# A change to a kernel

A Trainium2 kernel in Tile. Each change is traced through the code before it is run; then its result is given, and at the end why.

## The inputs

From the reference program:

~~~python
D_MODEL = 1024
BATCH = 1
SEQ = 512
DEPTH = 2
MEM_LEN = 256
HEAD_DIM = D_MODEL // 16
N_RET_HEADS = 8
N_ATT_HEADS = 8
RET_WIDTH = N_RET_HEADS * HEAD_DIM
ATT_WIDTH = N_ATT_HEADS * HEAD_DIM
MIX_WIDTH = RET_WIDTH + ATT_WIDTH
IN_WIDTH = 4 * RET_WIDTH + 3 * ATT_WIDTH
RET_CHUNK = 128
DILATED_PATTERNS = ((128, 1), (512, 4), (2048, 16))
ATT_BLOCK = 64
N_MEM_HEADS = 4
MEM_HEAD_DIM = D_MODEL // N_MEM_HEADS
PEER_HEADS = 8
PEER_N_KEYS = 128
PEER_N_EXPERTS = PEER_N_KEYS * PEER_N_KEYS
PEER_TOPK = 16
PEER_QUERY_DIM = 256
PEER_HALF = PEER_QUERY_DIM // 2
PEER_TOKEN_BLOCK = 128
RMS_EPS = 1e-6
NEG_INF = -1e30
kernel_name = 'hybrid_retention_dilated_peer_encoder'
_drawn_inputs = setup_inputs
def setup_inputs(seed: int = 0) -> dict:
    key = jax.random.key(seed)
    ks = jax.random.split(key, 20)
    f32 = jnp.float32
    def normal(k, shape, scale):
        return jax.random.normal(k, shape, f32) * scale
    def gain(k, shape):
        return 1.0 + 0.05 * jax.random.normal(k, shape, f32)
    base_logit = jnp.log(2.0 ** (5.0 + jnp.arange(N_RET_HEADS, dtype=f32)) - 1.0)
    return {
        'x': normal(ks[0], (BATCH, SEQ, D_MODEL), 1.0),
        'mem': normal(ks[1], (BATCH, MEM_LEN, D_MODEL), 1.0),
        'norm_mix': gain(ks[2], (DEPTH, D_MODEL)),
        'w_in': normal(ks[3], (DEPTH, D_MODEL, IN_WIDTH), D_MODEL ** -0.5),
        'ret_decay_logit': base_logit[None, None, :] + 0.1 * jax.random.normal(ks[4], (DEPTH, 2, N_RET_HEADS), f32),
        'ret_norm_gain': gain(ks[5], (DEPTH, RET_WIDTH)),
        'att_norm_gain': gain(ks[6], (DEPTH, ATT_WIDTH)),
        'w_out': normal(ks[7], (DEPTH, MIX_WIDTH, D_MODEL), MIX_WIDTH ** -0.5),
        'norm_mem': gain(ks[8], (DEPTH, D_MODEL)),
        'norm_mem_kv': gain(ks[9], (DEPTH, D_MODEL)),
        'w_mem_q': normal(ks[10], (DEPTH, D_MODEL, D_MODEL), D_MODEL ** -0.5),
        'w_mem_kv': normal(ks[11], (DEPTH, D_MODEL, 2 * D_MODEL), D_MODEL ** -0.5),
        'w_mem_o': normal(ks[12], (DEPTH, D_MODEL, D_MODEL), D_MODEL ** -0.5),
        'norm_ffn': gain(ks[13], (DEPTH, D_MODEL)),
        'peer_w_query': normal(ks[14], (DEPTH, D_MODEL, PEER_HEADS * PEER_QUERY_DIM), D_MODEL ** -0.5),
        'peer_sub_keys': normal(ks[15], (DEPTH, 2, PEER_N_KEYS, PEER_HALF), PEER_HALF ** -0.5),
        'peer_expert_down': normal(ks[16], (DEPTH, PEER_N_EXPERTS, D_MODEL), D_MODEL ** -0.5),
        'peer_expert_up': normal(ks[17], (DEPTH, PEER_N_EXPERTS, D_MODEL), (PEER_HEADS * PEER_TOPK) ** -0.5),
        'norm_final': gain(ks[18], (D_MODEL,)),
    }
def setup_inputs(seed=0):
    import zlib
    import numpy as np
    out = dict(_drawn_inputs(seed))
    spreads = {}
    factors = {'norm_mem': 8.0, 'norm_mem_kv': 5.764, 'norm_ffn': 4.888}
    for name, (base, spread) in spreads.items():
        noise = np.random.default_rng([zlib.crc32(name.encode()), seed]).standard_normal(out[name].shape)
        drawn = base * np.exp(spread * noise) if base else spread * noise
        out[name] = __import__('jax').numpy.asarray(drawn.astype(out[name].dtype))
    for name, factor in factors.items():
        out[name] = (out[name] * factor).astype(out[name].dtype)
    return out
~~~

## The kernel

This version passes the check below. Parts that the changes do not touch are left out, as marked.

~~~python
import math
from contextlib import ExitStack
import concourse.bass as bass
import concourse.tile as tile
from concourse import mybir
from concourse._compat import with_exitstack
F32 = mybir.dt.float32
F32R = mybir.dt.float32r
BF = mybir.dt.bfloat16
F16 = mybir.dt.float16
I32 = mybir.dt.int32
U32 = mybir.dt.uint32
U16 = mybir.dt.uint16
AF = mybir.ActivationFunctionType
OP = mybir.AluOpType
AX = mybir.AxisListType.X
PSUM = bass.MemoryType.PSUM
DRAM = bass.MemoryType.DRAM
D = 1024
S = 512
L = 2
NB = 4
KT = 8
MEM = 256
NK = 128
NE = NK * NK
SLOTS = 128
HD = 64
EPS = 1e-6
WREL = 896
SIZES = [16, 8, 5, 4, 3, 2, 2, 2]
NCAND = 50
GSC = 4096.0
ND = 384
TB = 16
OB = 8
GI = 8
QB = 3
CB = 10
LAG = 24
EMIT = (2,)
TCK = {"schedule_with_timeline_sim": True}
RB = 3
CA = 3
A4 = 3
B2 = 3
WR = 4
KH = 7
AH = 5
NOW = 1
FP = ((0, 1, 0), (1, 1, 1))
GA = 1
GSTEP = 2
SIDE = 262
class Kernel:
    def __init__(self, ctx, tc, a, out):
        self.ctx, self.tc, self.nc, self.a, self.out = ctx, tc, tc.nc, a, out
    def pool(self, st, name, bufs=1, space=None, side=None):
        kw = {"reuse_waits": "tile"} if space is None else {"space": space}
        if side:
            kw["side"] = side
        return st.enter_context(self.tc.tile_pool(name=name, bufs=bufs, **kw))
    def bcast_rows(self, dst, src, offset, n):
        ap = bass.AP(tensor=src.tensor, offset=src.offset + offset, ap=[[0, 128], [1, n]])
        self.nc.sync.dma_start(dst, ap)
    def rstd(self, pool, ss, n, width):
        nc = self.nc
        v = pool.tile([128, width], F32, name="rs_v", bufs=2)
        nc.vector.tensor_scalar(v, ss, 1.0 / n, EPS, op0=OP.mult, op1=OP.add)
        yi = pool.tile([128, width], I32, name="rs_y", bufs=2)
# ... lines 71 to 73 left out
        b = pool.tile([128, width], F32, name="rs_b", bufs=2)
        for _ in range(3):
# ... lines 76 to 79 left out
    def norm_rows(self, pool, xs, gain, keep=None, tag=("nr_h", 2)):
        nc = self.nc
        for i, x in enumerate(xs):
            h = (keep or {}).get(i)
            if h is None:
                h = pool.tile([128, D], F32, name=tag[0], bufs=tag[1])
            ss = pool.tile([128, 1], F32, name="nr_ss", bufs=2)
            nc.scalar.activation(h, x, AF.Square, accum_out=ss)
            r = self.rstd(pool, ss, D, 1)
            nc.vector.scalar_tensor_tensor(h, x, r, gain, op0=OP.mult, op1=OP.mult)
            yield i, h
    def split(self, hi, lo, src):
        self.nc.scalar.activation(hi, src, AF.Copy)
        self.nc.vector.tensor_sub(lo, src, hi)
    def to_T(self, h, out, col, out2=None, col2=0):
        nc = self.nc
        for g in range(2):
            pt = self.ps.tile([128, 4, 128], F32, name="t", bufs=2)
            for k in range(4):
                kk = 4 * g + k
                nc.tensor.transpose(pt[:, k, :], h[:, kk * 128:(kk + 1) * 128], self.ident)
            self.parts(out, (slice(4 * g, 4 * g + 4), slice(col, col + 128)), pt)
            if out2:
                self.parts(out2, (slice(4 * g, 4 * g + 4), slice(col2, col2 + 128)), pt)
    def parts(self, out, at, src):
        o = [t[:, at[0], at[1]] for t in out]
        if len(o) == 2:
            self.split(*o, src)
        else:
            self.nc.scalar.activation(o[0], src, AF.Copy)
    def wload(self, src):
        raw = self.wp.tile([128, D], F32, name="w_raw", bufs=WR)
        self.nc.sync.dma_start(raw if len(src.shape) == 2 else raw.rearrange("p (a b) -> p a b", a=src.shape[1]), src)
        return raw
    def wsplit(self, src, pool=None):
        raw = self.wload(src)
        hi = (pool or self.wp).tile([128, D], F32R, name="w_hi", bufs=2 if pool else 3)
        lo = (pool or self.wp).tile([128, D], F32R, name="w_lo", bufs=2 if pool else 3)
        self.split(hi, lo, raw)
        return hi, lo
    def weights(self, w, c0, full):
        for g in range(2):
            src = w[g * 512:(g + 1) * 512, c0:c0 + 256].rearrange("(k p) c -> p k c", p=128)
            parts = (self.wload(src),) if full else self.wsplit(src)
            yield [t.rearrange("p (k c) -> p k c", k=4) for t in parts]
    def proj_T(self, *args):
        for _ in self.proj_T_steps(*args):
            pass
    def proj_N(self, *args):
        for _ in self.proj_N_steps(*args):
            pass
    def proj_T_steps(self, w, c0, ncols, hT, T, evac):
        nc = self.nc
        pairs = ((0, 0), (0, 1), (1, 0)) if len(hT) == 2 else ((0, 0),)
        for u in range(ncols // 256):
            wt = list(self.weights(w, c0 + u * 256, len(hT) == 1))
            for s in range(2):
                ps = self.ps.tile([128, 512], F32, name="pj", bufs=2)
# ... lines 138 to 143 left out
    def proj_N_steps(self, w, c0, ncols, hT, blocks, evac):
        nc = self.nc
        pairs = ((0, 0), (0, 1), (1, 0)) if len(hT) == 2 else ((0, 0),)
        for u in range(ncols // 256):
            wt = list(self.weights(w, c0 + u * 256, len(hT) == 1))
            for i in range(blocks):
                ps = self.ps.tile([128, 512], F32, name="pj", bufs=2)
# ... lines 151 to 157 left out
    def setup(self):
# ... lines 159 to 162 left out
        self.ps = self.pool(self.ctx, "psum", space=PSUM)
        self.ident = c.tile([128, 128], F32, name="ident")
        self.iota_r = c.tile([128, NK, OB], F16, name="iota_r")
        self.iota_c = c.tile([128, NCAND, 16], F16, name="iota_c")
        with ExitStack() as st:
            t = self.pool(st, "setup", side="right")
            jp = t.tile([128, 128], I32, name="jp", bufs=2)
            nc.gpsimd.iota(jp, pattern=[[1, 128]], base=0, channel_multiplier=-1)
            nc.vector.tensor_scalar(self.ident, jp, 0.0, None, op0=OP.is_equal)
            jp = t.tile([128, 128], I32, name="jp", bufs=2)
            nc.gpsimd.iota(jp, pattern=[[1, 128]], base=0, channel_multiplier=0)
            iota = t.tile([128, 128], F32, name="iota")
# ... lines 175 to 178 left out
        for b in range(NB):
            t = self.xpool.tile([128, D], F32, name=f"x{b}")
            nc.sync.dma_start(t, a["x"][0, b * 128:(b + 1) * 128, :])
            self.x.append(t)
    def log_gamma(self, pool, l):
        nc = self.nc
        z = pool.tile([128, 16], F32, name="lg_z")
        self.bcast_rows(z, self.a["ret_decay_logit"], l * 16, 16)
        n = pool.tile([128, 16], F32, name="lg_n")
        nc.vector.tensor_scalar(n, z, -1.0, None, op0=OP.mult)
        nc.vector.tensor_tensor(n, z, n, op=OP.min)
        e = pool.tile([128, 16], F32, name="lg_e")
        nc.scalar.activation(e, n, AF.Exp)
        s = pool.tile([128, 16], F32, name="lg_s")
# ... lines 193 to 195 left out
        s2 = pool.tile([128, 16], F32, name="lg_s2")
        nc.vector.tensor_mul(s2, s, s)
        p = pool.tile([128, 16], F32, name="lg_p")
# ... lines 199 to 203 left out
        lg = pool.tile([128, 16], F32, name="lg")
        nc.vector.scalar_tensor_tensor(lg, z, 0.0, p, op0=OP.min, op1=OP.add)
        return lg
    def q_stack(self, sb, p, scale):
        nc = self.nc
        q = sb.tile([128, 2, S], F32R, name="Q", bufs=QB)
        lo = sb.tile([128, S], F32R, name="qlo", bufs=2)
        for j in range(2):
            r = slice(64 * j, 64 * j + 64)
            nc.scalar.activation(q[r, j, :], p[r, :], AF.Copy, scale=scale)
            nc.vector.scalar_tensor_tensor(lo[r, :], p[r, :], scale, q[r, j, :], op0=OP.mult, op1=OP.subtract)
            o = slice(64 - 64 * j, 128 - 64 * j)
            nc.scalar.dma_start(q[o, j, :].bitcast(F32), lo[r, :].bitcast(F32))
        return q
    def k_stack(self, sb, p, scale):
        nc = self.nc
        hi = sb.tile([128, 2, S], F32R, name="K1", bufs=QB)
        lo = sb.tile([128, 2, S], F32R, name="K2", bufs=QB)
        for j in range(2):
            r = slice(64 * j, 64 * j + 64)
            o = slice(64 - 64 * j, 128 - 64 * j)
            nc.scalar.activation(hi[r, j, :], p[r, :], AF.Copy, scale=scale)
            nc.scalar.dma_start(hi[o, j, :].bitcast(F32), hi[r, j, :].bitcast(F32))
            nc.vector.scalar_tensor_tensor(lo[r, j, :], p[r, :], scale, hi[r, j, :], op0=OP.mult, op1=OP.subtract)
            nc.scalar.dma_start(lo[o, j, :].bitcast(F32), lo[r, j, :].bitcast(F32))
        return hi, lo
    def heads(self, sb, w, cq, ck, hT, sq, sk):
        for u in range(2):
            qs, ks = [], []
            self.proj_T(w, cq + u * 256, 256, hT, S, lambda ct, p: qs.append(self.q_stack(sb, p, sq)))
            self.proj_T(w, ck + u * 256, 256, hT, S, lambda ct, p: ks.append(self.k_stack(sb, p, sk)))
            for c in range(2):
                for j in range(2):
                    yield 4 * u + 2 * c + j, qs[c][:, j, :], [k[:, j, :] for k in ks[c]]
    def norm_heads(self, sb, cat, gain, g, silu=None):
# ... lines 239 to 241 left out
        sq = sb.tile([128, NB, 256], F32, name="nr_h", bufs=2)
        nc.scalar.activation(sq, v, AF.Square)
        ss = sb.tile([128, 16], F32, name="hss", bufs=2)
# ... lines 245 to 251 left out
    def mix(self, l, kvp):
        nc, a, ps = self.nc, self.a, self.ps
        with ExitStack() as st:
# ... lines 255 to 258 left out
            relp = ea.tile([128, WREL], F16, name="relp")
            nc.sync.dma_start(relp, a["relpos"])
            reln = ea.tile([128, WREL], F16, name="reln")
            nc.sync.dma_start(reln, a["relneg"])
            gain = sb.tile([128, D], F32, name="gain")
            self.bcast_rows(gain, a["norm_mix"], l * D, D)
            hT = (sb.tile([128, KT, S], F32R, name="T_hi"), sb.tile([128, KT, S], F32R, name="T_lo"))
# ... lines 266 to 268 left out
            def N_out(c0, silu=False):
                t = ea.tile([128, NB, 512], F32, name="rv", bufs=2)
                def evac(i, c, p):
                    o = t[:, i, c:c + 256]
                    if silu:
                        nc.scalar.activation(o, p, AF.Exp, scale=-1.0)
                        nc.vector.tensor_scalar(o, o, 1.0, None, op0=OP.add)
                        nc.vector.reciprocal(o, o)
                        nc.vector.tensor_mul(o, p, o)
                    else:
                        nc.scalar.activation(o, p, AF.Copy)
# ... lines 280 to 282 left out
            cat = sb.tile([128, NB, D], F32, name="cat")
            for h, q, ks in self.heads(ea, w, 0, 512, hT, 1.0, HD ** -0.5):
                dm = ea.tile([128, WREL], F32, name="dm", bufs=2)
# ... lines 286 to 289 left out
                for kb in range(NB):
                    s = ps.tile([128, 512], F32, name="s", bufs=2)
                    for i in range(2):
                        nc.tensor.matmul(s, ks[i][:, kb * 128:(kb + 1) * 128], q, start=(i == 0), stop=(i == 1))
                    pt = ea.tile([128, 512], F32, name="pt", bufs=5)
# ... lines 295 to 297 left out
                po = ps.tile([128, NB, HD], F32, name="og"[h % 2])
# ... lines 299 to 303 left out
            gcat = sb.tile([128, D], F32, name="gain")
# ... lines 305 to 310 left out
            den = sb.tile([128, 8, NB], F32, name="den")
            rden = sb.tile([128, 8, NB], F32, name="rden")
            for h, q, ks in self.heads(ea, w, 2048, 2560, hT, HD ** -0.5, 1.0):
                if h == KH:
                    kT = self.mem_norm(l, sb)
                bias = ea.tile([128, WREL], F32, name="dm", bufs=2)
                nc.sync.dma_start(bias, a["att_bias"][h])
                po = ps.tile([128, NB, HD], F32, name="og"[h % 2])
                for qb in range(NB):
                    s = ps.tile([128, 512], F32, name="s", bufs=2)
                    for i in range(2):
                        nc.tensor.matmul(s, q[:, qb * 128:(qb + 1) * 128], ks[i], start=(i == 0), stop=(i == 1))
                    p = ea.tile([128, 512], F32, name="p", bufs=3)
                    m = ea.tile([128, 2], F32, name="m", bufs=4)
# ... lines 325 to 328 left out
                    tp = ps.tile([128, 4, 128], F32, name="t", bufs=2)
                    for kb in range(NB):
                        nc.tensor.transpose(tp[:, kb, :], p[:, kb * 128:(kb + 1) * 128], self.ident)
                    pt = ea.tile([128, 4, 128], F32, name="pt", bufs=5)
# ... lines 333 to 349 left out
            cT = (cp.tile([128, KT, S], F32R, name="C_hi"), cp.tile([128, KT, S], F32R, name="C_lo"))
            for k in range(KT):
                pt = ps.tile([128, NB, 128], F32, name="t", bufs=2)
# ... lines 353 to 355 left out
            def ev_x(i, c, p):
                nc.vector.tensor_add(self.x[i][:, c:c + 256], p, self.x[i][:, c:c + 256])
# ... lines 358 to 361 left out
    def mem_norm(self, l, sb):
        nc, a = self.nc, self.a
        kT = sb.tile([128, KT, S], F32R, name="T_hi")
        kT = (kT[:, :, :MEM], kT[:, :, MEM:])
        t = sb.tile([128, 4, D], F32, name="T_lo")
        self.bcast_rows(t[:, 3, :], a["norm_mem_kv"], l * D, D)
        for i in range(2):
            x = t[:, i, :]
            nc.sync.dma_start(x, a["mem"][0, i * 128:(i + 1) * 128, :])
            ss = sb.tile([128, 1], F32, name="nr_ss", bufs=2)
# ... lines 372 to 376 left out
    def mem_kv(self, l, lp, hT):
        nc, a = self.nc, self.a
        self.mk = lp.tile([128, KT, MEM], F32, name="mk")
        self.mv = lp.tile([128, 2, D], F32, name="mv")
        def ev_k(ct, p):
            nc.scalar.activation(self.mk[:, ct, :], p, AF.Copy, scale=256 ** -0.5)
        self.proj_T(a["w_mem_kv"][l], 0, D, hT, MEM, ev_k)
        yield
        def ev_v(i, c, p):
            nc.scalar.activation(self.mv[:, i, c:c + 256], p, AF.Copy)
        self.proj_N(a["w_mem_kv"][l], D, D, hT, 2, ev_v)
    def tail(self, l, pair, sb, gp, lp):
        nc, a, ps = self.nc, self.a, self.ps
        xs = self.x[2 * pair:2 * pair + 2]
        gain = sb.tile([128, D], F32, name="a4", bufs=A4)
        self.bcast_rows(gain, a["norm_mem"], l * D, D)
        def operand(full, name):
            if full:
                return sb.tile([128, KT, 256], F32, name=name),
            return sb.tile([128, KT, 256], F32R, name="P_hi"), sb.tile([128, KT, 256], F32R, name="P_lo")
        hT = operand(FP[pair][0], "P_lo")
# ... lines 398 to 400 left out
        qT = gp.tile([128, KT, 256], F32, name="mq", bufs=2)
        def ev_q(ct, p):
            nc.scalar.activation(qT[:, ct, :], p, AF.Copy)
        yield from self.proj_T_steps(a["w_mem_q"][l], 0, D, hT, 256, ev_q)
        oT = operand(FP[pair][1], "P_hi")
        for hh in range(2):
            pT = sb.tile([128, 2, 2, 256], F32, name="a4", bufs=A4)
            for b in range(2):
                s = ps.tile([128, 2, 256], F32, name="s", bufs=2)
# ... lines 410 to 414 left out
                m = sb.tile([128, 8], F32, name="mm", bufs=4)
                nc.vector.reduce_max(m[:, 0:2], s, axis=AX)
                nc.vector.tensor_scalar(m[:, 2:4], m[:, 0:2], -1.0, None, op0=OP.mult)
                p = sb.tile([128, 2, 256], F32, name="b2", bufs=B2)
# ... lines 419 to 424 left out
                tp = ps.tile([128, 4, 128], F32, name="t", bufs=2)
# ... lines 426 to 429 left out
            for j in range(2):
                hd = 2 * hh + j
                po = ps.tile([128, 2, 256], F32, name="o", bufs=1)
# ... lines 433 to 439 left out
        def ev_x(i, c, p):
            nc.vector.tensor_add(xs[i][:, c:c + 256], p, xs[i][:, c:c + 256])
        yield from self.proj_N_steps(a["w_mem_o"][l], 0, D, oT, 2, ev_x)
        gain = sb.tile([128, D], F32, name="a4", bufs=A4)
        self.bcast_rows(gain, a["norm_ffn"], l * D, D)
        d = 2 * pair * 128
        inner = d + 256 <= ND
        hT = [t[:, :, d:d + 256] for t in self.hT] if inner else operand(FP[pair][2], "P_lo")
        keep = {}
        for i in range(2):
            b = 2 * pair + i
            if b * 128 >= ND:
                keep[i] = self.hn[b] = lp.tile([128, D], F32, name=f"hn{b}")
        for i, h in self.norm_rows(sb, xs, gain, keep, ("a4", A4)):
            b = 2 * pair + i
            self.to_T(h, hT, i * 128, self.hT if b * 128 < ND and not inner else None, b * 128)
        yield
        R = [Route(self, l, 2 * pair + i, gp, lp) for i in range(2)]
        self.routes += R
        q2 = {}
        def ev_p(ct, p):
            hd, c = divmod(ct, 2)
            if c == 0:
                q2[0] = sb.tile([128, 2, 256], F32, name="b2", bufs=B2)
# ... lines 464 to 466 left out
            for i in range(2):
                sc = ps.tile([128, 2, 128], F32, name="s", bufs=2)
# ... lines 469 to 471 left out
                wk = sb.tile([128, 2, 128], F32, name="b2", bufs=B2)
# ... lines 473 to 475 left out
    def top16(self, v, idx, src, wk):
        nc = self.nc
        nc.vector.max(v[:, 0:8], src)
        nc.vector.max_index(idx[:, 0:8], v[:, 0:8], src)
        nc.vector.match_replace(wk, v[:, 0:8], src, -3e38)
        nc.vector.max(v[:, 8:16], wk)
        nc.vector.max_index(idx[:, 8:16], v[:, 8:16], wk)
    def sparse(self, b, r, gp, lp):
        nc, a = self.nc, self.a
        ei = r.ei
        act = lp.tile([128, SLOTS], F32, name=f"act{b}")
        c = lp.tile([128, SLOTS], F32, name=f"cf{b}")
        def gather(tab, j):
            t = gp.tile([128, D], F32, name="row", bufs=RB)
            nc.gpsimd.indirect_dma_start(out=t, out_offset=None, in_=tab,
                                         in_offset=bass.IndirectOffsetOnAxis(ap=ei[:, j:j + 1], axis=0))
            return t
        for j in range(SLOTS):
            t = gather(a["expert_down"], j)
            nc.vector.scalar_tensor_tensor(t, t, 1.0, self.hn[b], op0=OP.mult, op1=OP.mult, accum_out=act[:, j:j + 1])
            yield
        nc.scalar.activation(c, act, AF.Gelu_apprx_tanh)
        nc.vector.tensor_mul(c, c, r.g)
        for j in range(SLOTS):
            t = gather(a["expert_up"], j)
            nc.vector.scalar_tensor_tensor(self.x[b], t, c[:, j:j + 1], self.x[b], op0=OP.mult, op1=OP.add)
            yield
    def dense(self, l, sb, ap, gates, late_pool, side):
        nc, a, ps = self.nc, self.a, self.ps
        nb = ND // 128
        banks = ["s", "s", "t", "t", "o", "g", "pj", "pj"]
        acc = [[ps.tile([128, 512], F32, name=banks[2 * b + h], bufs=banks.count(banks[2 * b + h])) for h in range(2)]
               for b in range(2)]
        spare = banks[2 * nb:]
        hi, lo = self.hT
        gview = self.Gd.rearrange("n p i t -> p n i t")
        started = set()
        def load_gates(pool, i1, b0, b1, name, bufs):
            n = 128 // TB
            gt = pool.tile([128, (b1 - b0) * n, GI, TB], F32, name=name, bufs=bufs)
            nc.sync.dma_start(gt, gview[:, b0 * n:b1 * n, i1:i1 + GI, :])
            return gt
        def down(i1):
            dh, dl = (t.rearrange("p (k e) -> p k e", k=KT) for t in self.wsplit(a["down_T"][l, i1]))
            bank = spare[i1 % len(spare)]
            pa = ps.tile([128, 512], F32, name=bank, bufs=banks.count(bank))
            for k in range(KT):
                nc.tensor.matmul(pa[:, :ND], dh[:, k, :], hi[:, k, :], start=(k == 0), stop=False)
                nc.tensor.matmul(pa[:, :ND], dh[:, k, :], lo[:, k, :], start=False, stop=False)
                nc.tensor.matmul(pa[:, :ND], dl[:, k, :], hi[:, k, :], start=False, stop=(k == KT - 1))
            return pa
        def gelu(pool, pa, b0, b1, name, bufs):
            c = pool.tile([128, (b1 - b0) * 128], F32, name=name, bufs=bufs)
            nc.scalar.activation(c, pa[:, b0 * 128:b1 * 128], AF.Gelu_apprx_tanh)
            return c
        def gated(c, gt, i1):
            nc.vector.tensor_mul(c.rearrange("p (n t) -> p n t", t=TB), c.rearrange("p (n t) -> p n t", t=TB),
                                 gt[:, :, i1 % GI, :])
            ch = sb.tile([128, ND], F32R, name="ch", bufs=2)
            cl = sb.tile([128, ND], F32R, name="cl", bufs=2)
            n = c.shape[1]
            self.split(ch[:, :n], cl[:, :n], c)
            return ch, cl
        def up_table(i1):
            return self.wsplit(a["expert_up"][l * NE + i1 * NK:l * NE + (i1 + 1) * NK, :], pool=sb)
        def up(cc, uu, b0, b1, last):
            for b in range(b0, b1):
                s = slice((b - b0) * 128, (b - b0 + 1) * 128)
                for x, y in ((0, 0), (0, 1), (1, 0)):
                    for h in range(2):
                        nc.tensor.matmul(acc[b][h], cc[x][:, s], uu[y][:, h * 512:(h + 1) * 512],
                                         start=(b, h) not in started, stop=last and x == 1)
                        started.add((b, h))
        late, owed = {}, 0.0
        for i1 in range(LAG):
            if i1 % GI == 0:
                ga = load_gates(sb, i1, 0, NOW, "gta", GA)
            pa = down(i1)
            c = gelu(ap, pa, 0, NOW, "ca", CA)
            late[i1] = gelu(ap if i1 < AH else sb, pa, NOW, nb, "cb", AH if i1 < AH else LAG - AH)
            uu = up_table(i1)
            up(gated(c, ga, i1), uu, 0, NOW, False)
            take(gates, GSTEP)
        take(gates, 1000)
        lt, rest = late_pool()
        side = side(lt)
        acc.append([ps.tile([128, 512], F32, name=banks[2 * nb - 2 + h], bufs=banks.count(banks[2 * nb - 2 + h]))
                    for h in range(2)])
        gt = None
        for i1 in range(LAG, NK):
            if i1 % GI == 0:
                gt = load_gates(lt, i1, 0, nb, "gt", 2)
            pa = down(i1)
            c = gelu(lt, pa, 0, nb, "c", 3)
            uu = up_table(i1)
            up(gated(c, gt, i1), uu, 0, nb, i1 == NK - 1)
            n = i1 - LAG - 4
            if 0 <= n < LAG:
                if n % GI == 0:
                    gb = load_gates(lt, n, NOW, nb, "gtb", 1)
                uu = up_table(n)
                up(gated(late[n], gb, n), uu, NOW, nb, False)
            owed += SIDE / (NK - LAG)
            take(side, int(owed))
            owed -= int(owed)
        take(side, 1000)
        for b in range(nb):
            xb = self.x[b]
            for h in range(2):
                nc.vector.tensor_add(xb[:, h * 512:(h + 1) * 512], acc[b][h], xb[:, h * 512:(h + 1) * 512])
    def layer(self, l):
        nc, a = self.nc, self.a
        with ExitStack() as lst:
            st = lst.enter_context(ExitStack())
            self.mix(l, st)
            lp = self.pool(lst, "layer", side="right")
            dp = self.pool(lst, "gdram", space=DRAM)
            self.hn, self.routes = {}, []
            self.Gd = dp.tile([ND // TB, 128, NK, TB], F32, name="Gd")
            self.hT = (lp.tile([128, KT, ND], F32R, name="hT_hi"), lp.tile([128, KT, ND], F32R, name="hT_lo"))
            self.keysT = lp.tile([128, 2, NK], F32, name="keysT")
            nc.sync.dma_start(self.keysT, a["keys_T"][l].rearrange("c d k -> d c k"))
            ap = self.pool(lst, "ahead", side="right")
            gst = lst.enter_context(ExitStack())
            gp = self.pool(gst, "gates", side="right")
            with st:
                sb = self.pool(st, "tail")
                t0, t1 = (self.tail(l, pair, sb, gp, lp) for pair in range(2))
                for t, n in ((t0, 11), (t1, 1), (t0, 1), (t1, 4), (t0, 1000)):
                    take(t, n)
                side = chain(*[r.choose() for r in self.routes[:NOW]])
                for n, _ in enumerate(t1):
                    take(side, EMIT[n] if n < len(EMIT) else EMIT[-1])
                take(side, 1000)
            gates = chain(*[r.choose() for r in self.routes[NOW:] if r.b * 128 < ND])
            def late_pool():
                gst.close()
                return self.pool(lst, "dense2"), 0
            def sparse(sb):
                for r in self.routes:
                    if r.b * 128 >= ND:
                        r.sb = sb
                        yield from r.half(0)
                        yield from r.half(1)
                        r.rows(lp)
                        yield from self.sparse(r.b, r, sb, lp)
            self.dense(l, self.pool(lst, "dense"), ap, gates, late_pool, sparse)
    def final(self):
        nc, a = self.nc, self.a
        with ExitStack() as st:
            sb = self.pool(st, "fin")
            gain = sb.tile([128, D], F32, name="gain")
            self.bcast_rows(gain, a["norm_final"], 0, D)
            for b, h in self.norm_rows(sb, self.x, gain):
                nc.sync.dma_start(self.out[0, b * 128:(b + 1) * 128, :], h)
class Route:
    def __init__(self, k, l, b, sb, lp):
        self.k, self.l, self.b, self.sb = k, l, b, sb
        i = b % 2
        if b * 128 >= ND:
            i, sb = b, lp
        self.sv = sb.tile([128, 8, 2, 16], F32, name=f"sv{i}")
        self.si = sb.tile([128, 8, 2, 16], U32, name=f"si{i}")
        self.ef = sb.tile([128, SLOTS], F32, name=f"ef{i}")
        self.g = lp.tile([128, SLOTS], F32, name=f"g{b}")
    def half(self, hf):
        nc, sb = self.k.nc, self.sb
        hs = slice(4 * hf, 4 * hf + 4)
        sv, si = self.sv[:, hs], self.si[:, hs]
        sif = sb.tile([128, 4, 2, 16], F32, name="sif", bufs=2)
        nc.vector.tensor_copy(sif, si)
        cand = sb.tile([128, 4, NCAND], F32, name="cand")
        cande = sb.tile([128, 4, NCAND], F32, name="cande")
        o = 0
        for r, n in enumerate(SIZES):
            nc.vector.tensor_add(cand[:, :, o:o + n], sv[:, :, 0, r:r + 1].to_broadcast([128, 4, n]), sv[:, :, 1, 0:n])
            nc.vector.scalar_tensor_tensor(cande[:, :, o:o + n], sif[:, :, 0, r:r + 1].to_broadcast([128, 4, n]),
                                           float(NK), sif[:, :, 1, 0:n], op0=OP.mult, op1=OP.add)
            o += n
        nc.vector.tensor_add(cand[:, :, o:o + 8], sv[:, :, 0, 8:16], sv[:, :, 1, 0:1].to_broadcast([128, 4, 8]))
        nc.vector.scalar_tensor_tensor(cande[:, :, o:o + 8], sif[:, :, 0, 8:16], float(NK),
                                       sif[:, :, 1, 0:1].to_broadcast([128, 4, 8]), op0=OP.mult, op1=OP.add)
        best = sb.tile([128, 4, 16], F32, name="best", bufs=2)
        pos = sb.tile([128, 4, 16], U32, name="pos", bufs=2)
        for h in range(4):
            wk = sb.tile([128, NCAND], F32, name="wkc")
            self.k.top16(best[:, h, :], pos[:, h, :], cand[:, h, :], wk)
        posf = sb.tile([128, 4, 16], F16, name="posf", bufs=2)
        nc.vector.tensor_copy(posf, pos)
        for h in range(0, 4, 2):
            wide = sb.tile([128, 2, NCAND, 16], U16, name="wide")
            nc.scalar.activation(wide, cande[:, h:h + 2, :, None].to_broadcast([128, 2, NCAND, 16]), AF.Copy)
            pick = sb.tile([128, 2, NCAND, 16], U16, name="pick")
            nc.vector.tensor_tensor(pick, self.k.iota_c[:, None].to_broadcast([128, 2, NCAND, 16]),
                                    posf[:, h:h + 2, None, :].to_broadcast([128, 2, NCAND, 16]), op=OP.is_equal)
            nc.vector.tensor_mul(pick, pick, wide)
            n = NCAND
            while n > 2:
                m = n // 2
                nc.vector.tensor_add(pick[:, :, 0:m], pick[:, :, 0:m], pick[:, :, n - m:n])
                n -= m
            yield
            o = (4 * hf + h) * 16
            nc.vector.tensor_add(self.ef[:, o:o + 32].rearrange("p (h j) -> p h j", j=16), pick[:, :, 0], pick[:, :, 1])
        gd = sb.tile([128, 4, 16], F32, name="gd", bufs=2)
        nc.vector.tensor_sub(gd, best, best[:, :, 0:1].to_broadcast([128, 4, 16]))
        nc.scalar.activation(gd, gd, AF.Exp)
        gs = sb.tile([128, 4], F32, name="gs", bufs=2)
        nc.vector.reduce_sum(gs, gd, axis=AX)
        nc.vector.reciprocal(gs, gs)
        nc.vector.tensor_mul(self.g[:, hf * 64:hf * 64 + 64].rearrange("p (h k) -> p h k", k=16), gd,
                             gs[:, :, None].to_broadcast([128, 4, 16]))
    def choose(self):
        yield from self.half(0)
        yield from self.half(1)
        yield from self.gates()
    def rows(self, lp):
        self.ei = lp.tile([128, SLOTS], I32, name=f"ei{self.b}")
        self.k.nc.vector.tensor_scalar(self.ei, self.ef, float(self.l * NE), None, op0=OP.add)
    def gates(self):
        k, nc, sb, ps = self.k, self.k.nc, self.sb, self.k.ps
        tp = ps.tile([128, 4, 128], F32, name="o", bufs=1)
        nc.tensor.transpose(tp[:, 0, :], self.ef, k.ident)
        nc.tensor.transpose(tp[:, 1, :], self.g, k.ident)
        ei = sb.tile([128, SLOTS], I32, name="gi_e")
        nc.vector.tensor_copy(ei, tp[:, 0, :])
        ii = sb.tile([128, 3, SLOTS], I32, name="gi_i")
# ... lines 703 to 705 left out
        iT = sb.tile([128, 3, 128], F16, name="gi_T")
        nc.vector.tensor_copy(iT, ii)
        gg = sb.tile([128, 2, 128], F16, name="gi_g")
        nc.scalar.activation(gg[:, 0, :], tp[:, 1, :], AF.Copy, scale=GSC)
        nc.vector.scalar_tensor_tensor(gg[:, 1, :], tp[:, 1, :], GSC, gg[:, 0, :], op0=OP.mult, op1=OP.subtract)
        def same(j, n, name):
            t = sb.tile([128, n, 128], F16, name=name)
            v = [128, n, 128 // OB, OB]
            nc.vector.tensor_tensor(t.rearrange("p n (a b) -> p n a b", b=OB),
                                    k.iota_r[:, 0:n, None, :].to_broadcast(v),
                                    iT[:, j, None, :].rearrange("p n (a b) -> p n a b", b=OB).to_broadcast(v),
                                    op=OP.is_equal)
            return t
        low, high = same(1, 16, "gi_v"), [None, same(2, 8, "gi_u")]
        high[0] = sb.tile([128, 8, 128], F16, name="gi_w")
# ... lines 721 to 723 left out
        for tb in range(128 // TB):
            stage = sb.tile([128, NK, TB], F32, name="mq", bufs=2)
            for ob in range(TB // OB):
                ts = slice(tb * TB + ob * OB, tb * TB + ob * OB + OB)
                oh = [sb.tile([128, NK, OB], F16, name=f"oh{j}", bufs=2) for j in range(3)]
# ... lines 729 to 734 left out
                for q in range(OB // 4):
                    pg = ps.tile([128, 4, 128], F32, name="go"[q % 2], bufs=1)
# ... lines 737 to 744 left out
            yield
def take(it, n):
    for _ in range(n):
        if next(it, it) is it:
            return
def chain(*its):
    for it in its:
        yield from it
@with_exitstack
def peer_encoder(ctx, tc, a, out):
    k = Kernel(ctx, tc, a, out)
    k.setup()
    for l in range(L):
        k.layer(l)
    k.final()
def _constants(np):
    p = np.arange(128)[:, None]
    rel = np.arange(WREL)[None, :] - 384 - p
    d = np.abs(rel)
    count = (d <= 64).astype(np.float64)
    count += (d % 4 == 0) & (d <= 256)
    count += (d % 16 == 0)
    logc = np.where(count > 0, np.log(np.maximum(count, 1.0)), -1e30)
    slopes = 2.0 ** -(np.arange(8) + 1.0)
    bias = np.where(count[None] > 0, logc[None] - slopes[:, None, None] * d[None], -1e30)
    return {"relpos": np.maximum(rel, 0).astype(np.float16), "relneg": np.maximum(-rel, 0).astype(np.float16),
            "att_bias": bias.astype(np.float32)}
def _arrays(np, inputs):
    t = {k: np.ascontiguousarray(v) for k, v in inputs.items()}
    down, up, keys = t.pop("peer_expert_down"), t.pop("peer_expert_up"), t.pop("peer_sub_keys")
    t["keys_T"] = np.ascontiguousarray(keys.transpose(0, 1, 3, 2))
    t["expert_down"] = down.reshape(L * NE, D)
    t["expert_up"] = up.reshape(L * NE, D)
    t["down_T"] = np.ascontiguousarray(down.reshape(L, NK, NK, KT, 128).transpose(0, 1, 4, 3, 2))
    t.update(_constants(np))
    return t
def kernel(**inputs):
# ... lines 782 to 786 left out
    aps = {k: nc.dram_tensor(f"in_{k}", v.shape, mybir.dt.from_np(v.dtype), kind="ExternalInput").ap()
           for k, v in arrays.items()}
    out = nc.dram_tensor("out_0", (1, S, D), F32, kind="ExternalOutput").ap()
# ... lines 790 to 794 left out
~~~

## The check

Each version is built for the chip and then run in the instruction-level simulator with its race detector on. The run must end, and the outputs must be finite and agree with the reference within bounds. A version can fail by a data race, a semaphore race, a deadlock, NaN or inf, wrong values, a read of memory that it has not written, or a refusal by the build. The simulator fills memory that was never written with NaN and refuses most reads of bytes that still belong to an earlier tile. Tile gives a tile its slot at its first write; tiles of one tag take their slots in the order in which the code first writes them, while other ready work may be reordered; a deadlock over slots is found when the kernel is built.

## Change 1, to the kernel above

~~~diff
--- before.py
+++ after.py
@@ -38,17 +38,21 @@
 QB = 3
 CB = 10
 LAG = 24
-EMIT = (2,)
+LAG0 = 16
+EMIT = (3,) * 8
 TCK = {"schedule_with_timeline_sim": True}
 RB = 3
-CA = 3
+CA = 6
+ORDER = "0" * 11 + "10" + "1111" + "0" * 8 + "1" * 7
+DP = (0, 0, 0, 0, 1, 1, 1, 1)
+BANKS = ("s", "s"), ("t", "t"), ("o", "g")
 A4 = 3
 B2 = 3
 WR = 4
 KH = 7
 AH = 5
 NOW = 1
-FP = ((0, 1, 0), (1, 1, 1))
+FP = ((0, 0, 0), (0, 1, 1))
 GA = 1
 GSTEP = 2
 SIDE = 262
@@ -385,8 +389,9 @@
         def ev_v(i, c, p):
             nc.scalar.activation(self.mv[:, i, c:c + 256], p, AF.Copy)
         self.proj_N(a["w_mem_kv"][l], D, D, hT, 2, ev_v)
-    def tail(self, l, pair, sb, gp, lp):
+    def tail(self, l, pair, pools, gp, lp):
         nc, a, ps = self.nc, self.a, self.ps
+        sb = pools["tail"]
         xs = self.x[2 * pair:2 * pair + 2]
         gain = sb.tile([128, D], F32, name="a4", bufs=A4)
         self.bcast_rows(gain, a["norm_mem"], l * D, D)
@@ -444,7 +449,10 @@
         self.bcast_rows(gain, a["norm_ffn"], l * D, D)
         d = 2 * pair * 128
         inner = d + 256 <= ND
-        hT = [t[:, :, d:d + 256] for t in self.hT] if inner else operand(FP[pair][2], "P_lo")
+        if inner:
+            hT = [t[:, :, d:d + 256] for t in self.hT]
+        else:
+            hT = pools["hq"].tile([128, KT, 256], F32, name="hq"),
         keep = {}
         for i in range(2):
             b = 2 * pair + i
@@ -454,6 +462,7 @@
             b = 2 * pair + i
             self.to_T(h, hT, i * 128, self.hT if b * 128 < ND and not inner else None, b * 128)
         yield
+        sb = pools["tail"]
         R = [Route(self, l, 2 * pair + i, gp, lp) for i in range(2)]
         self.routes += R
         q2 = {}
@@ -500,89 +509,6 @@
             t = gather(a["expert_up"], j)
             nc.vector.scalar_tensor_tensor(self.x[b], t, c[:, j:j + 1], self.x[b], op0=OP.mult, op1=OP.add)
             yield
-    def dense(self, l, sb, ap, gates, late_pool, side):
-        nc, a, ps = self.nc, self.a, self.ps
-        nb = ND // 128
-        banks = ["s", "s", "t", "t", "o", "g", "pj", "pj"]
-        acc = [[ps.tile([128, 512], F32, name=banks[2 * b + h], bufs=banks.count(banks[2 * b + h])) for h in range(2)]
-               for b in range(2)]
-        spare = banks[2 * nb:]
-        hi, lo = self.hT
-        gview = self.Gd.rearrange("n p i t -> p n i t")
-        started = set()
-        def load_gates(pool, i1, b0, b1, name, bufs):
-            n = 128 // TB
-            gt = pool.tile([128, (b1 - b0) * n, GI, TB], F32, name=name, bufs=bufs)
-            nc.sync.dma_start(gt, gview[:, b0 * n:b1 * n, i1:i1 + GI, :])
-            return gt
-        def down(i1):
-            dh, dl = (t.rearrange("p (k e) -> p k e", k=KT) for t in self.wsplit(a["down_T"][l, i1]))
-            bank = spare[i1 % len(spare)]
-            pa = ps.tile([128, 512], F32, name=bank, bufs=banks.count(bank))
-            for k in range(KT):
-                nc.tensor.matmul(pa[:, :ND], dh[:, k, :], hi[:, k, :], start=(k == 0), stop=False)
-                nc.tensor.matmul(pa[:, :ND], dh[:, k, :], lo[:, k, :], start=False, stop=False)
-                nc.tensor.matmul(pa[:, :ND], dl[:, k, :], hi[:, k, :], start=False, stop=(k == KT - 1))
-            return pa
-        def gelu(pool, pa, b0, b1, name, bufs):
-            c = pool.tile([128, (b1 - b0) * 128], F32, name=name, bufs=bufs)
-            nc.scalar.activation(c, pa[:, b0 * 128:b1 * 128], AF.Gelu_apprx_tanh)
-            return c
-        def gated(c, gt, i1):
-            nc.vector.tensor_mul(c.rearrange("p (n t) -> p n t", t=TB), c.rearrange("p (n t) -> p n t", t=TB),
-                                 gt[:, :, i1 % GI, :])
-            ch = sb.tile([128, ND], F32R, name="ch", bufs=2)
-            cl = sb.tile([128, ND], F32R, name="cl", bufs=2)
-            n = c.shape[1]
-            self.split(ch[:, :n], cl[:, :n], c)
-            return ch, cl
-        def up_table(i1):
-            return self.wsplit(a["expert_up"][l * NE + i1 * NK:l * NE + (i1 + 1) * NK, :], pool=sb)
-        def up(cc, uu, b0, b1, last):
-            for b in range(b0, b1):
-                s = slice((b - b0) * 128, (b - b0 + 1) * 128)
-                for x, y in ((0, 0), (0, 1), (1, 0)):
-                    for h in range(2):
-                        nc.tensor.matmul(acc[b][h], cc[x][:, s], uu[y][:, h * 512:(h + 1) * 512],
-                                         start=(b, h) not in started, stop=last and x == 1)
-                        started.add((b, h))
-        late, owed = {}, 0.0
-        for i1 in range(LAG):
-            if i1 % GI == 0:
-                ga = load_gates(sb, i1, 0, NOW, "gta", GA)
-            pa = down(i1)
-            c = gelu(ap, pa, 0, NOW, "ca", CA)
-            late[i1] = gelu(ap if i1 < AH else sb, pa, NOW, nb, "cb", AH if i1 < AH else LAG - AH)
-            uu = up_table(i1)
-            up(gated(c, ga, i1), uu, 0, NOW, False)
-            take(gates, GSTEP)
-        take(gates, 1000)
-        lt, rest = late_pool()
-        side = side(lt)
-        acc.append([ps.tile([128, 512], F32, name=banks[2 * nb - 2 + h], bufs=banks.count(banks[2 * nb - 2 + h]))
-                    for h in range(2)])
-        gt = None
-        for i1 in range(LAG, NK):
-            if i1 % GI == 0:
-                gt = load_gates(lt, i1, 0, nb, "gt", 2)
-            pa = down(i1)
-            c = gelu(lt, pa, 0, nb, "c", 3)
-            uu = up_table(i1)
-            up(gated(c, gt, i1), uu, 0, nb, i1 == NK - 1)
-            n = i1 - LAG - 4
-            if 0 <= n < LAG:
-                if n % GI == 0:
-                    gb = load_gates(lt, n, NOW, nb, "gtb", 1)
-                uu = up_table(n)
-                up(gated(late[n], gb, n), uu, NOW, nb, False)
-            owed += SIDE / (NK - LAG)
-            take(side, int(owed))
-            owed -= int(owed)
-        take(side, 1000)
-        for b in range(nb):
-            xb = self.x[b]
-            for h in range(2):
-                nc.vector.tensor_add(xb[:, h * 512:(h + 1) * 512], acc[b][h], xb[:, h * 512:(h + 1) * 512])
     def layer(self, l):
         nc, a = self.nc, self.a
         with ExitStack() as lst:
@@ -595,31 +521,38 @@
             self.hT = (lp.tile([128, KT, ND], F32R, name="hT_hi"), lp.tile([128, KT, ND], F32R, name="hT_lo"))
             self.keysT = lp.tile([128, 2, NK], F32, name="keysT")
             nc.sync.dma_start(self.keysT, a["keys_T"][l].rearrange("c d k -> d c k"))
-            ap = self.pool(lst, "ahead", side="right")
             gst = lst.enter_context(ExitStack())
             gp = self.pool(gst, "gates", side="right")
-            with st:
-                sb = self.pool(st, "tail")
-                t0, t1 = (self.tail(l, pair, sb, gp, lp) for pair in range(2))
-                for t, n in ((t0, 11), (t1, 1), (t0, 1), (t1, 4), (t0, 1000)):
-                    take(t, n)
-                side = chain(*[r.choose() for r in self.routes[:NOW]])
-                for n, _ in enumerate(t1):
-                    take(side, EMIT[n] if n < len(EMIT) else EMIT[-1])
-                take(side, 1000)
-            gates = chain(*[r.choose() for r in self.routes[NOW:] if r.b * 128 < ND])
-            def late_pool():
-                gst.close()
-                return self.pool(lst, "dense2"), 0
-            def sparse(sb):
+            pst = lst.enter_context(ExitStack())
+            hq = self.pool(pst, "hq", side="right")
+            pools = {"tail": self.pool(st, "tail"), "hq": hq}
+            t0, t1 = (self.tail(l, pair, pools, gp, lp) for pair in range(2))
+            for t in ORDER:
+                take((t0, t1)[int(t)], 1)
+            st.close()
+            dense = Dense(self, l, self.pool(lst, "dense"))
+            pools["tail"] = self.pool(pst, "peer")
+            side = chain(*[r.choose() for r in self.routes])
+            for n in range(8):
+                take(t1, 1)
+                dense.ahead(DP[n])
+                take(side, EMIT[n])
+            take(t1, 1000)
+            pst.close()
+            dense.more = self.pool(lst, "more")
+            take(side, 13 * NOW - sum(EMIT))
+            dense.first(chain(side, *[r.choose() for r in self.routes[2:] if r.b * 128 < ND]))
+            gst.close()
+            late = self.pool(lst, "late")
+            def sparse():
                 for r in self.routes:
                     if r.b * 128 >= ND:
-                        r.sb = sb
+                        r.sb = late
                         yield from r.half(0)
                         yield from r.half(1)
                         r.rows(lp)
-                        yield from self.sparse(r.b, r, sb, lp)
-            self.dense(l, self.pool(lst, "dense"), ap, gates, late_pool, sparse)
+                        yield from self.sparse(r.b, r, late, lp)
+            dense.rest(late, sparse())
     def final(self):
         nc, a = self.nc, self.a
         with ExitStack() as st:
@@ -628,6 +561,93 @@
             self.bcast_rows(gain, a["norm_final"], 0, D)
             for b, h in self.norm_rows(sb, self.x, gain):
                 nc.sync.dma_start(self.out[0, b * 128:(b + 1) * 128, :], h)
+class Dense:
+    def __init__(self, k, l, sb):
+        self.k, self.l, self.sb = k, l, sb
+        self.nb = ND // 128
+        self.gview = k.Gd.rearrange("n p i t -> p n i t")
+        self.acc, self.started = {}, set()
+        self.ca, self.cb = {}, {}
+        self.n = 0
+    def bank(self, b):
+        for h in range(2):
+            self.acc[b, h] = self.k.ps.tile([128, 512], F32, name=BANKS[b][h], bufs=BANKS[b].count(BANKS[b][h]))
+    def load_gates(self, pool, i1, b0, b1, name, bufs):
+        n = 128 // TB
+        gt = pool.tile([128, (b1 - b0) * n, GI, TB], F32, name=name, bufs=bufs)
+        self.k.nc.sync.dma_start(gt, self.gview[:, b0 * n:b1 * n, i1:i1 + GI, :])
+        return gt
+    def down(self, i1):
+        k = self.k
+        dh, dl = (t.rearrange("p (k e) -> p k e", k=KT) for t in k.wsplit(k.a["down_T"][self.l, i1]))
+        hi, lo = k.hT
+        pa = k.ps.tile([128, 512], F32, name="pj", bufs=2)
+        for kk in range(KT):
+            for x, y in ((dh, hi), (dh, lo), (dl, hi)):
+                k.nc.tensor.matmul(pa[:, :ND], x[:, kk, :], y[:, kk, :], start=(kk == 0 and x is dh and y is hi),
+                                   stop=(kk == KT - 1 and x is dl))
+        return pa
+    def gelu(self, pool, pa, b0, b1, name, bufs):
+        c = pool.tile([128, (b1 - b0) * 128], F32, name=name, bufs=bufs)
+        self.k.nc.scalar.activation(c, pa[:, b0 * 128:b1 * 128], AF.Gelu_apprx_tanh)
+        return c
+    def gated(self, c, gt, i1):
+        v = c.rearrange("p (n t) -> p n t", t=TB)
+        self.k.nc.vector.tensor_mul(v, v, gt[:, :, i1 % GI, :])
+        n = c.shape[1]
+        ch = self.sb.tile([128, ND], F32R, name="ch", bufs=2)
+        cl = self.sb.tile([128, ND], F32R, name="cl", bufs=2)
+        self.k.split(ch[:, :n], cl[:, :n], c)
+        return ch, cl
+    def up(self, c, gt, i1, b0, b1, last=False):
+        k = self.k
+        r = self.l * NE + i1 * NK
+        uu = k.wsplit(k.a["expert_up"][r:r + NK, :], pool=self.sb)
+        cc = self.gated(c, gt, i1)
+        for b in range(b0, b1):
+            s = slice((b - b0) * 128, (b - b0 + 1) * 128)
+            for x, y in ((0, 0), (0, 1), (1, 0)):
+                for h in range(2):
+                    k.nc.tensor.matmul(self.acc[b, h], cc[x][:, s], uu[y][:, h * 512:(h + 1) * 512],
+                                       start=(b, h) not in self.started, stop=last and x == 1)
+                    self.started.add((b, h))
+    def ahead(self, n):
+        for i1 in range(self.n, min(self.n + n, LAG)):
+            pa = self.down(i1)
+            self.ca[i1] = self.gelu(self.sb, pa, 0, NOW, "ca", CA)
+            m = i1 >= LAG0
+            self.cb[i1] = self.gelu(self.more if m else self.sb, pa, NOW, self.nb, "cb", LAG - LAG0 if m else LAG0)
+            self.n = i1 + 1
+    def first(self, gates):
+        for b in range(2):
+            self.bank(b)
+        for i1 in range(LAG):
+            if i1 % GI == 0:
+                ga = self.load_gates(self.sb, i1, 0, NOW, "gta", GA)
+            self.ahead(i1 + 1 + CA - 2 - self.n)
+            self.up(self.ca.pop(i1), ga, i1, 0, NOW)
+            take(gates, GSTEP)
+        take(gates, 1000)
+    def rest(self, sb, side):
+        k = self.k
+        self.bank(2)
+        owed = 0.0
+        for i1 in range(LAG, NK):
+            if i1 % GI == 0:
+                gt = self.load_gates(sb, i1, 0, self.nb, "gt", 2)
+            self.up(self.gelu(sb, self.down(i1), 0, self.nb, "c", 3), gt, i1, 0, self.nb, i1 == NK - 1)
+            n = i1 - LAG - 4
+            if 0 <= n < LAG:
+                if n % GI == 0:
+                    gb = self.load_gates(sb, n, NOW, self.nb, "gtb", 1)
+                self.up(self.cb.pop(n), gb, n, NOW, self.nb)
+            owed += SIDE / (NK - LAG)
+            take(side, int(owed))
+            owed -= int(owed)
+        take(side, 1000)
+        for (b, h), t in self.acc.items():
+            x = k.x[b][:, h * 512:(h + 1) * 512]
+            k.nc.vector.tensor_add(x, t, x)
 class Route:
     def __init__(self, k, l, b, sb, lp):
         self.k, self.l, self.b, self.sb = k, l, b, sb
@@ -642,7 +662,7 @@
         nc, sb = self.k.nc, self.sb
         hs = slice(4 * hf, 4 * hf + 4)
         sv, si = self.sv[:, hs], self.si[:, hs]
-        sif = sb.tile([128, 4, 2, 16], F32, name="sif", bufs=2)
+        sif = sb.tile([128, 4, 2, 16], F32, name="sif")
         nc.vector.tensor_copy(sif, si)
         cand = sb.tile([128, 4, NCAND], F32, name="cand")
         cande = sb.tile([128, 4, NCAND], F32, name="cande")
@@ -655,12 +675,12 @@
         nc.vector.tensor_add(cand[:, :, o:o + 8], sv[:, :, 0, 8:16], sv[:, :, 1, 0:1].to_broadcast([128, 4, 8]))
         nc.vector.scalar_tensor_tensor(cande[:, :, o:o + 8], sif[:, :, 0, 8:16], float(NK),
                                        sif[:, :, 1, 0:1].to_broadcast([128, 4, 8]), op0=OP.mult, op1=OP.add)
-        best = sb.tile([128, 4, 16], F32, name="best", bufs=2)
-        pos = sb.tile([128, 4, 16], U32, name="pos", bufs=2)
+        best = sb.tile([128, 4, 16], F32, name="best")
+        pos = sb.tile([128, 4, 16], U32, name="pos")
         for h in range(4):
             wk = sb.tile([128, NCAND], F32, name="wkc")
             self.k.top16(best[:, h, :], pos[:, h, :], cand[:, h, :], wk)
-        posf = sb.tile([128, 4, 16], F16, name="posf", bufs=2)
+        posf = sb.tile([128, 4, 16], F16, name="posf")
         nc.vector.tensor_copy(posf, pos)
         for h in range(0, 4, 2):
             wide = sb.tile([128, 2, NCAND, 16], U16, name="wide")
@@ -677,7 +697,7 @@
             yield
             o = (4 * hf + h) * 16
             nc.vector.tensor_add(self.ef[:, o:o + 32].rearrange("p (h j) -> p h j", j=16), pick[:, :, 0], pick[:, :, 1])
-        gd = sb.tile([128, 4, 16], F32, name="gd", bufs=2)
+        gd = sb.tile([128, 4, 16], F32, name="gd")
         nc.vector.tensor_sub(gd, best, best[:, :, 0:1].to_broadcast([128, 4, 16]))
         nc.scalar.activation(gd, gd, AF.Exp)
         gs = sb.tile([128, 4], F32, name="gs", bufs=2)
~~~

### Trace

1. The diff, hunk by hunk.
 - Constants: LAG0=16, EMIT=(3,)*8, CA 3→6, ORDER, DP, BANKS; FP becomes ((0,0,0),(0,1,1)).
 - `tail`: takes a `pools` dict. The peer operand of pair 1 moves to the new pool `hq`, and `sb` is re-read after the `yield`.
 - `dense` is removed and becomes class `Dense`, with tags ca, cb, gta, ch, cl, w_hi, w_lo, gt, gtb, c and banks s, t, o, g, pj.
 - - `layer`: new pools hq, peer, more, late; new interleaving.
 - `Route.half`: sif, best, pos, posf, gd go from two buffers to one.

2. Step counts of the tails. ORDER gives t0 11+1+8=20 steps and t1 1+4+7=12, then 8 in the loop and up to 1000 more. Some yields of `tail` and `proj_T_steps` are in left-out lines. The pattern 20 = 12+8 matches eight column groups of a 2048-wide peer projection, so t1 would stand at the printed `yield` before `sb = pools["tail"]`. The exact count cannot be shown from the printed lines.

3. Closure of `sb`. `ev_p` reads the cell `sb`. For t1 it is rebound to the `peer` pool on resumption, after `pools["tail"] = self.pool(pst, "peer")`. For t0 it was bound to the tail pool, and t0's 20 steps come before `st.close()`. Tag b2 is then fresh in `peer`.

4. FP. Pair 0's oT is now split into P_hi and P_lo. Its hT held both until the q projection finished, which precedes oT's writes, so the single slots are free. Pair 1: hT split, oT full under P_hi. Both forms of `operand` are 8192 bytes. The printed `pairs` follows `len(hT)`, and the weights follow the same length.

5. hq operand. `pools["hq"].tile(...),` is a one-element tuple, so `parts` takes the one-copy branch into F32. This equals the old full form. Block 2 also goes to `self.hT` through `out2`, and column 256..384 of hT is written before the yield. So `down` in `ahead` (n=4..7) reads all 384 columns after a traced write.

6. Which routes are in `side`? `self.routes` is read before t1 resumes past its yield, so it holds routes 0 and 1. Each `choose` yields 2+2+1+8=13; 8 trips of 3 take 24, all of route 0 and all but two of route 1. `take(side, 13 - 24)` is an empty range. `first` then gets the rest plus `routes[2:]` with b*128<384, which is route 2. Route 3 goes to `sparse`. All three dense blocks of Gd are thus written before `rest` reads them. Route 0's part is written by trip n=4, before `load_gates(..., 0, NOW, "gta", GA)`.

7. Does the earlier t1 start lock the slot sv0? Route 2 has `i = b % 2` = 0 and uses sv0, si0, ef0 of `gp`, each with one slot, shared with route 0. In trip n=0, `take(t1, 1)` writes route 2's sv0 in the code before route 0's `half(0)` and `half(1)` read theirs. Route 2's first write must wait for those reads. The reads need route 0's finished top16, gp tags that route 0 writes first, and no PSUM. Held meanwhile are an "s" bank with `sc`, and possibly b2 slots and a pj bank; none is needed by `half`. Route 0's `gates` needs only "o" and "g". As ready work may be reordered around the waiting max, there is a way forward and no cycle. The wait is real, and it is the most exposed point of the change.

8. Single buffers in `half`. Routes write sif, best, pos, posf, gd in code order, each half's readers following. No later half's value is needed by an earlier one, so one slot only serialises.

9. Pool nesting. Left: tail closes, dense opens, then peer above it. Right: layer, gates, hq. `pst.close()` pops peer and hq, both on top. `more` sits on dense; `gst.close()` pops gates, now the top of the right; `late` sits on more. All closes are in stack order, and gp is last used in `take(gates, GSTEP)` in `first`.

10. Space in the tail phase, visible bytes per partition: constants 4160, x 16384, w_raw/w_hi/w_lo 40960, layer 35840, gates 55008, mk and mv 16384 (if in `kvp`), hq 8192, tail a4 12288 + P 16384 + b2 6144 + about 400. This is about 212144 against about 208 KiB. Against the passing version: the old ahead pool was 3·512+5·1024=6656, hq adds 8192, the halves save 512+256+256+128+256=1408, net +128. It fits narrowly.

11. Space with dense and peer: 61504 + 35840 + 55008 + 8192 = 160544. Dense is ca 3072, cb 16384, w_hi and w_lo 16384, ch and cl 6144, gta 4096 = 46080; peer's b2 is 6144. Total 212768, just below the limit of about 212,800. Unseen tiles could tip it, though the left-out lines of `ev_p` and `setup` show no sign of one. With more in place of hq and peer: 206624. With late (24576+4608+8192+12288+9696=59360): 61504+35840+46080+8192+59360=210976. All fit.

12. `Dense.ahead` and ca. Four tiles come ahead (n=4). `first`, i1=0: argument 0+1+4−4=1, so n=5; i1=10: one more, n=15; i1=19: n=24; i1=23: empty range. At most five ca tiles live against six. cb 0..15 use 16 slots in dense, 16..23 eight in `more`, which is set before `first`; `ahead` in the loop reaches only 3. Each is popped in `rest` at i1=28..51.

13. `down` flags: start only at kk=0 with dh and hi, stop at kk=7 with dl. The identities hold, being the same objects. One pj bank per chain, so the Trainium skill's rule that the first matmul of a group clears the bank's bits is met. acc: "s","s" and "t","t" in `first`, "o","g" in `rest` after all gates; one group per bank, start by `started`, stop at i1=127. acc[1] first starts at i1=24.

14. Shapes. ca [128,128] against gta [128,8,16]; cb [128,256] against gtb [128,16,16]; c [128,384] against gt [128,24,16]. ga is set at i1=0, gt at 24, gb at n=0. Final add: one PSUM input, x in SBUF, legal for VectorE; `sparse` touches only x[3].

15. Weighing. No printed line gives a wrong value, an unwritten read or a cycle. The riskiest new access is route 2's write of sv0 ahead of route 0's reads in code order; the slot's release after `sv, si = self.sv[:, hs], ...` reads in both halves closes it, and nothing those reads need is held. Next is the narrow margin of step 11, then the unseen yield count. A pass is the likely outcome; a build refusal for space or a slot deadlock are the remaining risks.

Verdict before the run: it passes the check (chance of passing: 75 in 100).

### Result

The version passed the check.

## Why change 1 passed

A near version deadlocked:

~~~text
DeadlockException: Deadlock detected!
Tile ch_7435 (needed by I-7437, InstActivation from kernel.py::95) is waiting for a slot of tag 'ch' (without tag= or offset=, a tile's tag is its name) of pool 'dense' (bufs=2); all of that tag's slots are held by ch_7251, ch_7339.
Tile ca_6560 (needed by I-6561, InstActivation from kernel.py::589) is waiting for a slot of tag 'ca' (without tag= or offset=, a tile's tag is its name) of pool 'dense' (bufs=6); all of that tag's slots are held by ca_5921, ca_5956, ca_6123, ca_6158, ca_6329, ca_6364.
[cut]
~~~

From that version to this one (the hunks that bear on the fault; 3 others are left out):

~~~diff
--- before.py
+++ after.py
@@ -38,11 +38,12 @@
 QB = 3
 CB = 10
-LAG = 16
-EMIT = (2,)
+LAG = 24
+LAG0 = 16
+EMIT = (3,) * 8
 TCK = {"schedule_with_timeline_sim": True}
 RB = 3
 CA = 6
 ORDER = "0" * 11 + "10" + "1111" + "0" * 8 + "1" * 7
-DP = (2,) * 8
+DP = (0, 0, 0, 0, 1, 1, 1, 1)
 BANKS = ("s", "s"), ("t", "t"), ("o", "g")
 A4 = 3
@@ -529,15 +531,16 @@
                 take((t0, t1)[int(t)], 1)
             st.close()
-            pools["tail"] = self.pool(lst, "peer")
             dense = Dense(self, l, self.pool(lst, "dense"))
-            side = chain(*[r.choose() for r in self.routes[:NOW]])
+            pools["tail"] = self.pool(pst, "peer")
+            side = chain(*[r.choose() for r in self.routes])
             for n in range(8):
                 take(t1, 1)
                 dense.ahead(DP[n])
-                take(side, EMIT[n] if n < len(EMIT) else EMIT[-1])
+                take(side, EMIT[n])
             take(t1, 1000)
-            take(side, 1000)
-            gates = chain(*[r.choose() for r in self.routes[NOW:] if r.b * 128 < ND])
-            dense.first(gates)
+            pst.close()
+            dense.more = self.pool(lst, "more")
+            take(side, 13 * NOW - sum(EMIT))
+            dense.first(chain(side, *[r.choose() for r in self.routes[2:] if r.b * 128 < ND]))
             gst.close()
             late = self.pool(lst, "late")
~~~

The most breakable place is the loop that alternates `take(t1, 1)` with `dense.ahead(DP[n])`. Every `ca` tile written there is freed only by an `up` in `first`, which the code writes after all of t1. `DP = (0, 0, 0, 0, 1, 1, 1, 1)` writes four, under `CA = 6`. In `first`, `ahead(i1 + 1 + CA - 2 - self.n)` keeps at most five live.

The near version had `DP = (2,) * 8`: sixteen tiles before the first `up`. Its message shows six `ca` held, `ca_6560` waiting, two `ch` held and `ch_7435` waiting. That fits two `gated` calls having freed two `ca`, so the ninth waits.

The link between the two waits is not printed but likely. `down(8)` and `down(9)` hold both `pj` banks for a `gelu` that has no `ca` slot. A later t1 projection then gets no `pj`, so its `sc` tiles on tag `s` are not written. The accumulators on `s` come after them in the code, so the `up` matmuls cannot run and the two `ch` stay held. The third `gated`, which would free the next `ca`, needs one.

The deciding rule, that tiles of one tag are first written in code order, is a stated rule of Tile; the slot counts come from the code and the message. The build found the cycle, so nothing reached a chip.

The trace in hindsight. Step 12 decided it: four tiles ahead in the loop and at most five live against six, which recounts. It did not say why an excess would be fatal (the `pj` and `s` chain). Step 4 is false in "Both forms of `operand` are 8192 bytes": the full form is one tile of 8·256·4 = 8192 bytes, the split form two, 16384; step 10 uses the right sum. The totals 212144, 212768, 206624 and 210976 recount.

The pass settles the doubts of steps 7 and 11: route 2's early claim on `sv0` makes no cycle, and unseen tiles do not use up the narrow margin. Steps 2 and 6 rested on unprinted yields for where t1 stands; the pass agrees with them but does not show the count.

To carry over. When a producer is moved ahead of its consumer inside another loop, count the tiles written before the first freeing read against the tag's slots. If they exceed it, follow which shared PSUM tags the stalled producer holds and whether the code before that read needs them.
